# Moving the low-half weight splits of the projection groups from the Pool engine to the Vector engine, as separate delayed steps in the plan

A Trainium2 kernel in raw Bass, reviewed for correctness before it was run.

## The reference

~~~python
import math
import jax, jax.numpy as jnp
from jax import lax
import numpy as np
D_MODEL = 1024
BATCH = 1
SEQ = 512
DEPTH = 1
DEC_BATCH = 1
DEC_SEQ = 256
PAST_LEN = 128
DIL_PAIRS = ((128, 1), (512, 4), (2048, 16))
N_DIL_GROUPS = 3
A_HEADS_PER_GROUP = 4
A_HEADS = N_DIL_GROUPS * A_HEADS_PER_GROUP
A_HEAD_DIM = 64
A_QKV = A_HEADS * A_HEAD_DIM
A_OUT = A_HEADS_PER_GROUP * A_HEAD_DIM
Q_BLOCK = 128
NEG_INF = -1e30
N_REL_BUCKETS = 32
REL_MAX_DISTANCE = 1024
GLA_HEADS = 4
GLA_K_WIDTH = D_MODEL // 2
GLA_V_WIDTH = D_MODEL
GLA_DK = GLA_K_WIDTH // GLA_HEADS
GLA_DV = GLA_V_WIDTH // GLA_HEADS
GATE_RANK = 16
GATE_TAU = 16.0
GLA_CHUNK = 64
N_GROUPS = 4
EXPERTS_PER_GROUP = 8
N_EXPERTS = N_GROUPS * EXPERTS_PER_GROUP
EXPERT_FF = 256
TOP_K_INNER = 2
EPS = 1e-6
SPLITS = (A_QKV, A_QKV, A_QKV, GLA_K_WIDTH, GLA_K_WIDTH, GLA_V_WIDTH, GLA_V_WIDTH, GATE_RANK, GATE_RANK, D_MODEL, D_MODEL)
IN_WIDTH = sum(SPLITS)
kernel_name = 'hybrid_dilated_gla_hmoe_encoder'
def rmsnorm(x, g):
    xf = x.astype(jnp.float32)
    r = xf * lax.rsqrt(jnp.mean(xf * xf, axis=-1, keepdims=True) + EPS)
    return (r * g.astype(jnp.float32)).astype(x.dtype)
def t5_buckets(rel):
    nb = N_REL_BUCKETS // 2
    max_exact = nb // 2
    ret = (rel > 0).astype(np.int64) * nb
    n = np.abs(rel)
    large = max_exact + (np.log(np.maximum(n, 1) / max_exact) / math.log(REL_MAX_DISTANCE / max_exact) * (nb - max_exact)).astype(np.int64)
    large = np.minimum(large, nb - 1)
    return (ret + np.where(n < max_exact, n, large)).astype(np.int32)
def dilated_group_attention(q, k, v, bias, rel):
    B, S, H, Dh = q.shape
    rel_j = jnp.asarray(rel, jnp.int32)
    nblk = S // Q_BLOCK
    q_blocks = q.reshape(B, nblk, Q_BLOCK, H, Dh).swapaxes(0, 1)
    scale = A_HEAD_DIM ** -0.5
    bias_f = bias.astype(jnp.float32)[None, :, None, :]
    def one_block(args):
        i, q_blk = args
        pos = i * Q_BLOCK + jnp.arange(Q_BLOCK, dtype=jnp.int32)
        kpos = pos[:, None] + rel_j[None, :]
        valid = (kpos >= 0) & (kpos < S)
        idx = jnp.clip(kpos, 0, S - 1)
        k_g = k[:, idx]
        v_g = v[:, idx]
        s = jnp.einsum('bqhd,bqjhd->bhqj', q_blk, k_g).astype(jnp.float32) * scale + bias_f
        s = jnp.where(valid[None, None], s, NEG_INF)
        lse = jax.nn.logsumexp(s, axis=-1)
        p = jnp.exp(s - lse[..., None])
        o = jnp.einsum('bhqj,bqjhd->bqhd', p.astype(v.dtype), v_g)
        return o, lse.swapaxes(1, 2)
    o, lse = lax.map(one_block, (jnp.arange(nblk, dtype=jnp.int32), q_blocks))
    o = o.swapaxes(0, 1).reshape(B, S, H, Dh)
    lse = lse.swapaxes(0, 1).reshape(B, S, H)
    return o, lse
def gla_chunked(q, k, v, logg, strict):
    B, S, H, dk = q.shape
    dv = v.shape[-1]
    n = S // GLA_CHUNK
    q, k, v, logg = [t.reshape(B, n, GLA_CHUNK, H, t.shape[-1]) for t in (q, k, v, logg)]
    b = jnp.cumsum(logg, axis=2)
    b_last = b[:, :, -1:]
    q_in = q * jnp.exp(b)
    k_in = k * jnp.exp(-b)
    k_out = k * jnp.exp(b_last - b)
    scores = jnp.einsum('bnihd,bnjhd->bnhij', q_in, k_in)
    mask = jnp.tril(jnp.ones((GLA_CHUNK, GLA_CHUNK), dtype=bool), -1 if strict else 0)
    scores = jnp.where(mask, scores, 0.0)
    o_intra = jnp.einsum('bnhij,bnjhv->bnihv', scores, v)
    def step(state, xs):
        q_c, k_c, v_c, decay_c = xs
        o_c = jnp.einsum('bihd,bhdv->bihv', q_c, state)
        state = decay_c[..., None] * state + jnp.einsum('bjhd,bjhv->bhdv', k_c, v_c)
        return state, o_c
    xs = (q_in.swapaxes(0, 1), k_out.swapaxes(0, 1), v.swapaxes(0, 1), jnp.exp(b_last[:, :, 0]).swapaxes(0, 1))
    state0 = jnp.zeros((B, H, dk, dv), jnp.float32)
    _, o_inter = lax.scan(step, state0, xs)
    return (o_intra + o_inter.swapaxes(0, 1)).reshape(B, S, H, dv)
def hier_moe(h, w_rg, b_rg, w_re, b_re, w_eg, w_eu, w_ed):
    T = h.shape[0]
    g_logits = (h @ w_rg + b_rg).astype(jnp.float32)
    pg = jax.nn.softmax(g_logits, axis=-1)
    pg_top, g_sel = lax.top_k(pg, 1)
    e_logits = (h @ w_re + b_re).astype(jnp.float32).reshape(T, N_GROUPS, EXPERTS_PER_GROUP)
    e_logits = jnp.take_along_axis(e_logits, g_sel[:, :, None], axis=1)[:, 0]
    pe = jax.nn.softmax(e_logits, axis=-1)
    pe_top, e_sel = lax.top_k(pe, TOP_K_INNER)
    pe_top = pe_top / jnp.sum(pe_top, axis=-1, keepdims=True)
    weights = pg_top * pe_top
    gidx = g_sel * EXPERTS_PER_GROUP + e_sel
    gate = jnp.sum(jax.nn.one_hot(gidx, N_EXPERTS, dtype=jnp.float32) * weights[..., None], axis=1).astype(h.dtype)
    out = jnp.zeros_like(h)
    for e in range(N_EXPERTS):
        a = jax.nn.silu(h @ w_eg[e]) * (h @ w_eu[e])
        out = out + gate[:, e:e + 1] * (a @ w_ed[e])
    return out
def encoder_layer(x, norm_mix, w_in, rel_bias, w_gate_f, b_gate_f, w_gate_b, b_gate_b, gla_norm,
                  w_proj_a, w_proj_b, w_out, norm_moe, w_rg, b_rg, w_re, b_re, w_eg, w_eu, w_ed):
    B, S, _ = x.shape
    dt = x.dtype
    h = rmsnorm(x, norm_mix)
    proj = h @ w_in
    split_points = np.cumsum(SPLITS)[:-1].tolist()
    qa, ka, va, qb, kb, vb, og, gf, gb, ma, mb = jnp.split(proj, split_points, axis=-1)
    qa = qa.reshape(B, S, A_HEADS, A_HEAD_DIM)
    ka = ka.reshape(B, S, A_HEADS, A_HEAD_DIM)
    va = va.reshape(B, S, A_HEADS, A_HEAD_DIM)
    outs, lses = [], []
    for g, (win, dil) in enumerate(DIL_PAIRS):
        half = win // (2 * dil)
        rel = dil * np.arange(-half, half + 1)
        bucket = jnp.asarray(t5_buckets(rel))
        hs = slice(g * A_HEADS_PER_GROUP, (g + 1) * A_HEADS_PER_GROUP)
        bias = rel_bias[bucket][:, hs].T
        o, l = dilated_group_attention(qa[:, :, hs], ka[:, :, hs], va[:, :, hs], bias, rel)
        outs.append(o)
        lses.append(l)
    w_grp = jax.nn.softmax(jnp.stack(lses), axis=0)
    oa = jnp.sum(w_grp[..., None].astype(dt) * jnp.stack(outs), axis=0)
    ya = oa.reshape(B, S, A_OUT) @ w_proj_a
    f32 = jnp.float32
    qb = qb.reshape(B, S, GLA_HEADS, GLA_DK).astype(f32) * (GLA_DK ** -0.5)
    kb = kb.reshape(B, S, GLA_HEADS, GLA_DK).astype(f32)
    vb = vb.reshape(B, S, GLA_HEADS, GLA_DV).astype(f32)
    logg_f = (jax.nn.log_sigmoid((gf @ w_gate_f + b_gate_f).astype(f32)) / GATE_TAU).reshape(B, S, GLA_HEADS, GLA_DK)
    logg_b = (jax.nn.log_sigmoid((gb @ w_gate_b + b_gate_b).astype(f32)) / GATE_TAU).reshape(B, S, GLA_HEADS, GLA_DK)
    o_f = gla_chunked(qb, kb, vb, logg_f, False)
    flip = lambda t: jnp.flip(t, axis=1)
    o_b = flip(gla_chunked(flip(qb), flip(kb), flip(vb), flip(logg_b), True))
    ob = rmsnorm(o_f + o_b, gla_norm).reshape(B, S, GLA_V_WIDTH).astype(dt) * jax.nn.silu(og)
    yb = ob @ w_proj_b
    mix = jax.nn.sigmoid(ma) * ya + jax.nn.sigmoid(mb) * yb
    x = x + mix @ w_out
    hm = rmsnorm(x, norm_moe).reshape(B * S, D_MODEL)
    x = x + hier_moe(hm, w_rg, b_rg, w_re, b_re, w_eg, w_eu, w_ed).reshape(B, S, D_MODEL)
    return x
def setup_inputs(seed: int = 0) -> dict:
    key = jax.random.key(seed)
    ks = jax.random.split(key, 24)
    nrm = lambda k, shape, s: jax.random.normal(k, shape, jnp.float32) * s
    L = DEPTH
    return {
        'x_prompt': nrm(ks[0], (BATCH, SEQ, D_MODEL), 1.0),
        'x_sample': nrm(ks[1], (DEC_BATCH, DEC_SEQ, D_MODEL), 1.0),
        'norm_mix': 1.0 + nrm(ks[2], (L, D_MODEL), 0.02),
        'w_in': nrm(ks[3], (L, D_MODEL, IN_WIDTH), D_MODEL ** -0.5),
        'rel_bias': nrm(ks[4], (N_REL_BUCKETS, A_HEADS), 0.5),
        'w_gate_f': nrm(ks[5], (L, GATE_RANK, GLA_K_WIDTH), GATE_RANK ** -0.5),
        'b_gate_f': nrm(ks[6], (L, GLA_K_WIDTH), 0.1),
        'w_gate_b': nrm(ks[7], (L, GATE_RANK, GLA_K_WIDTH), GATE_RANK ** -0.5),
        'b_gate_b': nrm(ks[8], (L, GLA_K_WIDTH), 0.1),
        'gla_norm': 1.0 + nrm(ks[9], (L, GLA_DV), 0.02),
        'w_proj_a': nrm(ks[10], (L, A_OUT, D_MODEL), A_OUT ** -0.5),
        'w_proj_b': nrm(ks[11], (L, GLA_V_WIDTH, D_MODEL), GLA_V_WIDTH ** -0.5),
        'w_out': nrm(ks[12], (L, D_MODEL, D_MODEL), D_MODEL ** -0.5),
        'norm_moe': 1.0 + nrm(ks[13], (L, D_MODEL), 0.02),
        'w_router_group': nrm(ks[14], (L, D_MODEL, N_GROUPS), D_MODEL ** -0.5),
        'b_router_group': nrm(ks[15], (L, N_GROUPS), 0.01),
        'w_router_expert': nrm(ks[16], (L, D_MODEL, N_EXPERTS), D_MODEL ** -0.5),
        'b_router_expert': nrm(ks[17], (L, N_EXPERTS), 0.01),
        'w_exp_gate': nrm(ks[18], (L, N_EXPERTS, D_MODEL, EXPERT_FF), D_MODEL ** -0.5),
        'w_exp_up': nrm(ks[19], (L, N_EXPERTS, D_MODEL, EXPERT_FF), D_MODEL ** -0.5),
        'w_exp_down': nrm(ks[20], (L, N_EXPERTS, EXPERT_FF, D_MODEL), EXPERT_FF ** -0.5),
        'norm_final': 1.0 + nrm(ks[21], (D_MODEL,), 0.02),
    }
def reference(x_prompt, x_sample, norm_mix, w_in, rel_bias, w_gate_f, b_gate_f, w_gate_b, b_gate_b,
              gla_norm, w_proj_a, w_proj_b, w_out, norm_moe, w_router_group, b_router_group,
              w_router_expert, b_router_expert, w_exp_gate, w_exp_up, w_exp_down, norm_final):
    def trunk(x):
        for l in range(DEPTH):
            x = encoder_layer(x, norm_mix[l], w_in[l], rel_bias, w_gate_f[l], b_gate_f[l], w_gate_b[l],
                              b_gate_b[l], gla_norm[l], w_proj_a[l], w_proj_b[l], w_out[l], norm_moe[l],
                              w_router_group[l], b_router_group[l], w_router_expert[l], b_router_expert[l],
                              w_exp_gate[l], w_exp_up[l], w_exp_down[l])
        return rmsnorm(x, norm_final)
    y_prompt = trunk(x_prompt)
    y_sample = trunk(x_sample)
    return (y_prompt, y_sample)
_drawn_inputs = setup_inputs
def setup_inputs(seed=0):
    import zlib
    import numpy as np
    out = dict(_drawn_inputs(seed))
    spreads = {}
    factors = {'gla_norm': 3.179,
     'b_router_group': 53.866,
     'b_router_expert': 10.261,
     'norm_final': 7.541}
    for name, (base, spread) in spreads.items():
        noise = np.random.default_rng([zlib.crc32(name.encode()), seed]).standard_normal(out[name].shape)
        drawn = base * np.exp(spread * noise) if base else spread * noise
        out[name] = __import__('jax').numpy.asarray(drawn.astype(out[name].dtype))
    for name, factor in factors.items():
        out[name] = (out[name] * factor).astype(out[name].dtype)
    return out
~~~

## The kernel before

This version passed the check below.

Parts that the change does not touch are left out, as marked.

~~~python
from contextlib import ExitStack
import concourse.bass as bass
from concourse import mybir
F32, F32R, I32, U32 = mybir.dt.float32, mybir.dt.float32r, mybir.dt.int32, mybir.dt.uint32
ALU = mybir.AluOpType
ACT = mybir.ActivationFunctionType
AX = mybir.AxisListType
P = 128
D = 1024
KD = D // P
S_PROMPT, S_SAMPLE = 512, 256
T = S_PROMPT + S_SAMPLE
NT = T // P
HALF = T // 2
SEQS = ((0, S_PROMPT // P), (S_PROMPT // P, S_SAMPLE // P))
NG = 3
AH = 4
HD = 64
AW = AH * HD
GH = 4
DK, DV = 128, 256
CH = 64
NCH = T // CH
RANK = 16
NE, NGRP, EPG, FF = 32, 4, 8, 256
NR = NGRP + NE
WRING = 3
SGR = 4
OVER = 11
SLOTS = NE + OVER
OEVEN = OVER + OVER % 2
NEG = -1e30
EPS = 1e-6
NBK = 32
VEC = 3 * P
NV = 1 + 2 * (NG - 1)
ROW = AW + 2 * AH
SKIP = 4096
C_QA, C_KA, C_VA = 0, 768, 1536
C_QB, C_KB, C_VB, C_OG = 2304, 2816, 3328, 4352
C_GATE = 5376
C_MA, C_MB = 5408, 6432
BANKS = 8
BT = 3
GW = 256
class Jobs:
    def __init__(self):
        self.by, self.count = [], {"act": 0, "dve": 0}
        self.evac = []
    def new(self, engine):
        self.by.append(engine)
        self.count[engine] += 1
        self.evac.append(self.count[engine])
        return len(self.by) - 1
class Step:
    def __init__(self, kind=None, a=None, b=None, d=None, dest=None, first=None, g=None, h=None, half=None,
                 heads=None, i=None, k=None, ktiles=None, lo=None, n=None, nc=None, q=None, s=None, t=None,
                 u=None, width=None):
        self.kind, self.a, self.b, self.d, self.dest, self.first, self.g = kind, a, b, d, dest, first, g
        self.h, self.half, self.heads, self.i, self.k, self.ktiles, self.lo = h, half, heads, i, k, ktiles, lo
        self.n, self.nc, self.q, self.s, self.t, self.u, self.width = n, nc, q, s, t, u, width
        self.job = self.sc = self.pt = self.pv = self.hi = self.prev = self.seq = None
        self.which = {"kind": kind, "a": a, "d": d, "dest": dest, "first": first, "h": h, "i": i, "s": s}
def interleave(a, b):
    out, j = [], 0
    for i, s in enumerate(a):
        out.append(s)
        while j < len(b) and (j + 1) * len(a) <= (i + 1) * len(b) + len(b) - 1 and j * len(a) < (i + 1) * len(b):
            out.append(b[j])
            j += 1
    return out + b[j:]
def plan():
    steps = []
    S = Step
    def groups():
# ... lines 76 to 82 left out
        for m in range(4):
            g += [("ma", m), ("mb", m), ("pa", m), ("pb", m)]
        g += [("out", m) for m in range(4)]
        return g
    glist = groups()
    gnum = {g: n for n, g in enumerate(glist)}
    def proj(name, idx):
        n = gnum[name, idx]
# ... lines 91 to 93 left out
        elif name == "gate":
            r = [S(kind="ws", g=n, b=0, s=s, dest=(name, idx)) for s in range(2)]
        elif name in ("qkb", "ma", "pa", "mb", "pb"):
            r = [S(kind="ws", g=n, b=b, s=s, dest=(name, idx)) for b in range(2) for s in range(2)]
        elif name == "v" and idx:
            stage = lambda i, half: [S(kind="vst", i=i, half=half, a=idx)] if i < NT else []
            r = stage(0, 0) + stage(0, 1)
            for i in range(NT):
# ... lines 102 to 155 left out
    for i in range(NT + 2):
        if i < NT:
            steps.append(S(kind="mix", i=i))
        if i >= 2:
            steps.append(S(kind="oaT", i=i - 2))
        steps += other[i:i + 1]
    def heavy(h):
        r = [S(kind="kot", h=h, q=q) for q in range(3)]
        for first, n in SEQS:
            nc_ = 2 * n
            r += [S(kind="state", h=h, first=first, nc=nc_, t=t, d=d) for t in range(nc_ - 1) for d in range(2)]
            for t in range(n + 1):
                if t < n:
                    r.append(S(kind="intra", h=h, i=first + t, first=first, n=n))
                if t:
                    r.append(S(kind="o", h=h, i=first + t - 1, first=first, n=n))
        return r
    steps += [S(kind=k, h=0) for k in ("soft", "cumul", "decay", "decay2")] + proj("qkb", 1)
    for h in range(GH):
        r = heavy(h)
        if h + 1 < GH:
            steps += [S(kind="z", h=h + 1, d=d, s=s) for d in range(2) for s in range(2)]
            r = r[0:3] + [S(kind="soft", h=h + 1)] + r[3:13] + [S(kind="cumul", h=h + 1)] + r[13:25] + [S(kind="decay", h=h + 1)] + r[25:]
            steps += interleave(r, proj("vb", h + 1))
            steps.append(S(kind="decay2", h=h + 1))
            steps += proj("qkb", h + 2) if h + 2 < GH else proj("og", 0)
        else:
            steps += interleave(r, proj("og", 1))
    steps.append(S(kind="gstat"))
    obT = lambda h: [S(kind="obT", h=h, i=i) for i in range(NT)]
    for h in (2, 3):
        r = proj("og", h)
        for i in range(NT):
            steps += [r[i], S(kind="ob", h=h, i=i)]
            if i % 2:
                steps.append(S(kind="ob", h=0, i=3 * (h - 2) + i // 2))
        steps += r[NT:]
    steps += interleave([S(kind="ob", h=1, i=i) for i in range(NT)] + obT(0) + obT(1) + obT(2) + obT(3), proj("ma", 0) + proj("mb", 0))
    for m in range(4):
        for name in ("ma", "mb", "pa", "pb") if m else ("pa", "pb"):
            steps += proj(name, m)
            if m == 3 and name == "mb":
                steps += [S(kind="mixT", k=k) for k in range(KD - 2)]
    steps += [S(kind="mixT", k=k) for k in range(KD - 2, KD)]
    steps += proj("out", 0) + proj("out", 1)
    r2, r3 = proj("out", 2), proj("out", 3)
    h2T = lambda i: [S(kind="h2T", i=i, half=h) for h in range(2)]
    for i in range(NT):
        steps.append(r2[i])
        if i >= 2:
            steps.append(S(kind="router", i=i - 2))
        if i == BT + 1:
            steps.append(S(kind="route", i=0))
        elif i == BT + 2:
            steps.append(S(kind="rank", i=0))
        steps += [r3[i], S(kind="norm2", i=i)]
        if i:
            steps += h2T(i - 1)
    steps += [S(kind="router", i=NT - 2)] + h2T(NT - 1) + [S(kind="router", i=NT - 1)]
    steps += [S(kind="route", i=1), S(kind="rank", i=1), S(kind="table")]
    jobs = Jobs()
    act_evacuates = {"q", "k", "v", "gate", "qkb", "vb", "og", "ma", "mb"}
    last_of_group = {}
    for s in steps:
        if s.kind in ("ws", "ts"):
            s.job = jobs.new("act" if s.dest[0] in act_evacuates else "dve")
            last_of_group[s.g] = s.job
        elif s.kind in ("vec", "pv", "z", "kot", "h2T"):
            s.job = jobs.new("act")
        elif s.kind in ("hT", "sc", "oaT", "state", "intra", "o", "obT", "router", "rank", "table"):
            s.job = jobs.new("dve")
        elif s.kind == "pt":
            s.job = jobs.new("act" if s.u.n % 2 else "dve")
        if s.kind == "sc":
            s.u.sc = s.job
        elif s.kind == "pt":
            s.u.pt = s.job
        elif s.kind == "pv":
            s.u.pv = s.job
    n = 0
    for s in steps:
        if s.kind in ("hT", "oaT", "obT"):
            n += 1
            s.hi = n
    for s in steps:
        if s.kind == "vst":
            s.seq = 2 * (NT * (s.a - 1) + s.i) + s.half
    prev = {}
    for s in steps:
        if s.kind == "state":
            s.prev = prev.get(s.d)
            prev[s.d] = s.job
    for n, s in enumerate([s for s in steps if s.kind == "o"]):
        s.seq = n
    for n, s in enumerate([s for s in steps if s.kind == "ob"]):
        s.seq = n
    for n, s in enumerate([s for s in steps if s.kind == "intra"]):
        s.seq = n
    return steps, glist, gnum, flat, jobs, last_of_group
def build(nc, A, outs):
    steps, glist, gnum, units, jobs, last_of_group = plan()
    NU = len(units)
    full = steps
# ... lines 259 to 263 left out
    with ctx:
        BASE = 16512
        KB = 1024
        def at(name, shape, dtype, kb):
            off = BASE + int(kb * KB)
            size = 4
            for x in shape[1:]:
                size *= x
            assert off + size <= 229344, (name, off + size)
            return nc.alloc_sbuf_tensor_at(name, shape, dtype, offset=off)
        small = [0]
        def const(name, shape, dtype=F32):
# ... lines 276 to 416 left out
        KHALF = KD // 2
        SHARES = ("front", "back", "down")
# ... lines 419 to 433 left out
        psum = [ctx.enter_context(nc.psum_tensor(f"bank{b}", [P, 512], F32)) for b in range(BANKS)]
        bank = lambda job: psum[job % BANKS]
        vec_d = nc.dram_tensor("vec_d", (NV * AH, VEC), F32, kind="Internal").ap()
        rep_d = nc.dram_tensor("rep_d", (NV * AH * P, VEC), F32, kind="Internal").ap()
        att_d = nc.dram_tensor("att_d", (2 * T, ROW), F32, kind="Internal").ap()
        h2_d = nc.dram_tensor("h2_d", (T, D), F32, kind="Internal").ap()
        y_d = nc.dram_tensor("y_d", (2 * T, D), F32, kind="Internal").ap()
        def sem(name):
            return ctx.enter_context(nc.semaphore(name))
# ... lines 443 to 484 left out
        B_XT, B_GU, B_AT, B_Y = (0, 1), (2, 3), (4, 7), (5, 6)
        LOOPED = 4
        FIRST, TURN = 2, 2 * WRING
# ... lines 488 to 520 left out
        def evac_sem(job):
            return act_evac if jobs.by[job] == "act" else dve_evac
        MAX, SUM = slice(AW, AW + AH), slice(AW + AH, ROW)
        def by_class(dst, src, half):
            parts = []
            for first, n in SEQS:
                lo, hi = max(first * P, half * HALF), min((first + n) * P, (half + 1) * HALF)
                if lo < hi:
                    u0, cnt = (lo - first * P) // n, (hi - lo) // n
                    d = dst[:, first * P:(first + n) * P].rearrange("p (r u) -> p r u", r=n)
                    parts.append((d[:, :, u0:u0 + cnt],
                                  src[:, lo - half * HALF:hi - half * HALF].rearrange("p (u r) -> p r u", r=n)))
            return parts
        def class_tokens(x, s):
            first, n = SEQS[0] if s.i < SEQS[1][0] else SEQS[1]
            ks = slice(KD // 2 * s.half, KD // 2 * (s.half + 1))
            return x[:, ks, first * P:(first + n) * P].rearrange("p k (u r) -> p k r u", r=n)[:, :, s.i - first, :].bitcast(F32)
        v_tiles = [s.job for s in steps if s.kind == "ts" and s.dest[0] == "v" and s.dest[1]]
        def stage_free(who, eng, s):
# ... lines 540 to 543 left out
        def x_rows(i):
            if i < S_PROMPT // P:
                return A["x_prompt"][0, i * P:(i + 1) * P, :]
            i -= S_PROMPT // P
            return A["x_sample"][0, i * P:(i + 1) * P, :]
        def bcast(ap1d, n):
            return bass.AP(ap1d.tensor, ap1d.offset, [[0, P], [1, n]])
        def group_parts(g):
            name, a = glist[g]
            w_in = A["w_in"][0]
            cols = {"q": C_QA, "k": C_KA, "v": C_VA, "vb": C_VB, "og": C_OG, "ma": C_MA, "mb": C_MB}
            if name in cols:
                return [(w_in[:, cols[name] + GW * a:cols[name] + GW * (a + 1)], KD, 0, GW)]
            if name == "gate":
                return [(w_in[:, C_GATE:C_GATE + 2 * RANK], KD, 0, 2 * RANK)]
            if name == "qkb":
                return [(w_in[:, C_QB + DK * a:C_QB + DK * (a + 1)], KD, 0, DK),
                        (w_in[:, C_KB + DK * a:C_KB + DK * (a + 1)], KD, DK, DK)]
            src = {"pa": A["w_proj_a"], "pb": A["w_proj_b"], "out": A["w_out"]}[name][0]
            return [(src[:, GW * a:GW * (a + 1)], 2 if name == "pa" else KD, 0, GW)]
        raw_value = {}
        total = [0, 0]
        for g in range(len(glist)):
            total[g % 2] += 16 * len(group_parts(g))
            raw_value[g] = total[g % 2]
        def group_shape(g):
            name, _ = glist[g]
            return (2 if name == "pa" else KD), (2 * RANK if name == "gate" else GW)
        def dve_splits(g):
            return g == 0 or glist[g - 1][0] == "pa"
        block = ctx.enter_context(nc.Block())
        @block.sync
        def _(sp):
            E_ = "sp"
            sp.dma_start(onehot[:, :, :], A["const_buckets"].rearrange("b (a n) -> b a n", a=NV)).then_inc(rel_in, 16)
            sp.dma_start(relx[0:NBK, :], A["rel_bias"]).then_inc(rel_in, 16)
            sp.dma_start(xin[:, 0, :], x_rows(0)).then_inc(x_in[0], 16)
            sp.dma_start(g_mix[:, :], bcast(A["norm_mix"], D)).then_inc(gmix_in, 16)
            for i in range(1, NT):
                sp.dma_start(xin[:, i, :], x_rows(i)).then_inc(x_in[i], 16)
            def replicate_vectors():
                need(sp, E_, act_evac, jobs.evac[find(kind="vec")[-1].job])
                sp.dma_start(vec_d.rearrange("(a h) n -> h a n", a=NV), vecs[:, :, :]).then_inc(vec_out, 16)
                sp.wait_ge(vec_out, 16)
                sp.dma_start(bass.AP(rep_d.tensor, 0, [[P * VEC, NV * AH], [VEC, P], [1, VEC]]),
                             bass.AP(vec_d.tensor, 0, [[VEC, NV * AH], [0, P], [1, VEC]])).then_inc(rep_out, 16)
            def bias_tables():
                sp.wait_ge(rep_out, 16)
                for v in range(NV):
                    out, width = (table[0][:, :, :], 2 * P) if v == 0 else (table[1 + (v - 1) // 2][:, (v - 1) % 2, :, :], P)
                    sp.dma_start(out, bass.AP(rep_d.tensor, v * AH * P * VEC + P - 1,
                                              [[VEC - 1, P], [P * VEC, AH], [1, width]])).then_inc(table_in, 16)
                for d, name in enumerate(("b_gate_f", "b_gate_b")):
                    sp.dma_start(gate_bias[:, d, :], A[name][0].rearrange("(h p) -> p h", p=P),
                                 allow_slow_non_contiguous=True).then_inc(small_in, 16)
            for s in steps:
                if s.kind == "w":
                    for g in (0, 1) if s.g == 0 else (s.g + 1,) if s.g + 1 < len(glist) else ():
                        if g >= 2:
                            need(sp, E_, wlo_done, g - 1)
                        for src, kb, c0, n in group_parts(g):
                            sp.dma_start(raw[:, g % 2, 0:kb, c0:c0 + n],
                                         src.rearrange("(k p) n -> p k n", p=P)).then_inc(raw_in[g % 2], 16)
                    if s.g == 0:
                        replicate_vectors()
                    elif s.g == 2:
                        bias_tables()
                if s.kind == "natural":
                    a = s.a
                    last = [u for u in units if u.a == a and u.i == s.i][-1]
# ... lines 614 to 637 left out
            def load(which, expert, e, r):
                for x in which:
                    if not (isinstance(e, int) and e < WRING):
                        sp.wait_ge(y_mm if x == "down" else gu_mm, e - WRING + 1 if r is not None else e)
                    slot = r or 0
                    sp.dma_start(m_raw[x][slot], src[x][:, bass.ds(expert, 1), :, :].rearrange("p e k n -> p (e k) n"))\
# ... lines 644 to 647 left out
            load(kinds, 1, 1, 1)
            sp.wait_ge(mm, len(jobs.by))
            evac_done(sp, E_, find(kind="table")[0].job)
            sp.dma_start(g_fin[:, :], bcast(A["norm_final"], D)).then_inc(gfin_in, 16)
# ... lines 652 to 674 left out
        def _(pool):
            E_ = "pool"
# ... lines 677 to 686 left out
            link(pool.memset(mask_f[:, :], 1))
            link(pool.memset(mask_b[:, :], 1))
            link(pool.affine_select(out=mask_f[:, :], in_=mask_f[:, :], compare_op=ALU.is_ge, fill=0,
                                    base=0, pattern=[[1, P]], channel_multiplier=-1))
            link(pool.affine_select(out=mask_b[:, :], in_=mask_b[:, :], compare_op=ALU.is_ge, fill=0,
                                    base=-1, pattern=[[-1, P]], channel_multiplier=1))
            link(pool.memset(mask_f[0:CH, CH:P], 0))
            link(pool.memset(mask_b[CH:P, 0:CH], 0))
            link(pool.memset(scan_mask[:, :], 1.0))
            link(pool.memset(scan_mask[:, :].rearrange("p (c t) -> p c t", t=CH)[:, :, 0:1], 0.0))
            pool.memset(scan_mask[:, 0:1], 0.0).then_inc(consts, 1)
            pool.wait_ge(consts, 2)
            pads, gs, mls = [0], [0], [0]
            for s in steps:
                if s.kind == "w":
                    gs[0] = s.g + 1
                    g = s.g
                    if g == 2:
                        need(pool, E_, mm, last_hT + 1)
                        need(pool, E_, dve_evac, jobs.evac[last_hT])
                        need(pool, E_, wlo_done, g)
                        link(pool.memset(pad[:, :, 0:CH], 0.0))
                        pool.memset(pad[:, :, 3 * P - CH:3 * P], 0.0).then_inc(pad_zero, 1)
                        pads[0] = 1
                    if dve_splits(g):
                        continue
                    kb, n = group_shape(g)
                    need(pool, E_, whi_done, g + 1)
                    need(pool, E_, wlo_done, g)
                    need(pool, E_, mlo_done, mls[0])
                    need(pool, E_, pad_zero, pads[0])
                    pool.tensor_tensor(w_lo[:, g % 2, 0:kb, 0:n], raw[:, g % 2, 0:kb, 0:n],
                                       w_hi[:, g % 2, 0:kb, 0:n].bitcast(F32), ALU.subtract).then_inc(wlo_done, 1)
                elif s.kind == "comb" or (s.kind == "cumul" and s.h + 1 < GH):
                    h = 0 if s.kind == "comb" else s.h + 1
                    if h == 0:
                        need(pool, E_, mm, units[-1].sc + 1)
                        need(pool, E_, wlo_done, gs[0])
                        link(pool.memset(wgate[:, :, :], 0.0))
                        link(pool.memset(ptg[:, :, :], 0.0))
                    else:
                        need(pool, E_, mm, find(kind="z", h=h - 1)[-1].job + 1)
                    pool.dma_start(wgate[0:RANK, 0, :], A["w_gate_f"][0][:, h * DK:(h + 1) * DK]).then_inc(wg_in, 16)
                    pool.dma_start(wgate[RANK:2 * RANK, 1, :], A["w_gate_b"][0][:, h * DK:(h + 1) * DK]).then_inc(wg_in, 16)
                elif s.kind == "gstat":
                    need(pool, E_, mm, find(kind="o")[-1].job + 1)
                    pool.dma_start(g_gla[:, :], bcast(A["gla_norm"], DV)).then_inc(ggla_in, 16)
                elif s.kind == "mixT" and s.k < KD - 2:
                    need(pool, E_, wlo_done, gs[0])
                    need(pool, E_, mlo_done, s.k)
                    mls[0] = s.k + 1
                    need(pool, E_, mhi_done, s.k + 1)
                    pool.tensor_tensor(mT_lo[:, s.k, :], mixf[:, s.k, :], mT_hi[:, s.k, :].bitcast(F32),
                                       ALU.subtract).then_inc(mlo_done, 1)
                elif s.kind == "norm2" and s.i == 0:
                    need(pool, E_, wlo_done, gs[0])
                    need(pool, E_, mlo_done, KD)
                    link(pool.memset(m_x[:, :, :], 0.0))
                    link(pool.memset(ones[:, :], 1.0))
# ... lines 746 to 759 left out
            def take_idx(e, p, ring):
                if not (isinstance(e, int) and e < ring):
                    pool.wait_ge(xt_mm, e + (1 - ring))
                pool.tensor_copy(x_idx[:, p:p + 1], slot_xy[:, 0, bass.ds(e, 1)]).then_inc(x_copied, 1)
# ... lines 764 to 769 left out
            def scatter(e, p, k):
                if not (isinstance(k, int) and k == 0):
                    pool.wait_ge(y_out[p], k * 16)
                pool.tensor_copy(y_idx[:, p:p + 1], slot_xy[:, 1, bass.ds(e, 1)]).then_inc(y_copied, 1)
# ... lines 774 to 798 left out
        def _(act):
            E_ = "act"
# ... lines 801 to 811 left out
            for s in steps:
                k = s.kind
                if k == "w":
# ... lines 815 to 817 left out
                    if g >= 2:
                        need(act, E_, mm, last_of_group[g - 2] + 1)
                    act.activation(w_hi[:, g % 2, 0:kb, 0:n], raw[:, g % 2, 0:kb, 0:n], ACT.Copy).then_inc(whi_done, 1)
                elif k == "vst":
                    stage_free(act, E_, s)
# ... lines 823 to 995 left out
            def result(e, p, k):
                act.wait_ge(y_mm, e + 1)
                if not (isinstance(k, int) and k == 0):
                    act.wait_ge(y_out[p], k * 16)
                for half in range(2):
# ... lines 1001 to 1009 left out
            def tile(e, p, k, r, u):
                silu(e, p, 2)
                if ahead(e, 2):
                    hi_weights("front", e + 2, p, 2, *later(r, u, 2))
                if not first(e):
                    result(e - 1, 1 - p, k - (1 - p))
                if ahead(e, 2):
                    hi_weights("back", e + 2, p, 2, *later(r, u, 2))
                hi_a(e, p, 2)
                if ahead(e, 2):
                    hi_x(e + 2, p, 2)
                if ahead(e, 1) and not first(e):
                    hi_weights("down", e + 1, 1 - p, 2, *later(r, u, 1))
            first_tiles(act.Fori, tile)
# ... lines 1024 to 1030 left out
                result(e, 0, k)
            beyond(act, beyond_tile)
            for i in range(NT):
                act.wait_ge(sum_done, i + 1)
                act.activation(junk3[:, :], x1[:, i, :], ACT.Square, accum_out=ss[:, i:i + 1]).then_inc(sq3, 1)
                act.wait_ge(sq3, i + 1)
                act.activation(std[:, i:i + 1], ss[:, i:i + 1], ACT.Sqrt, scale=1.0 / D, bias=eps[:, 0:1]).then_inc(std3, 1)
        @block.tensor
        def _(pe):
            E_ = "pe"
            def claim(s):
                if s.job >= BANKS:
                    evac_done(pe, E_, s.job - BANKS)
            def product3(out, pairs, split=None):
                n = len(pairs)
                for j, (l_hi, l_lo, r_hi, r_lo) in enumerate(pairs):
                    if split is not None:
                        need(pe, E_, split, j + 1)
                    pe.matmul(out, l_hi, r_hi, start=j == 0, stop=False)
                    pe.matmul(out, l_hi, r_lo, start=False, stop=False)
                    ins = pe.matmul(out, l_lo, r_hi, start=False, stop=j == n - 1)
                return ins
            for s in steps:
                k = s.kind
                if k in ("w", "vst", "norm", "natural", "comb", "mix", "soft", "cumul", "decay", "decay2", "ob", "gstat", "mixT", "norm2", "route"):
                    continue
                claim(s)
                b_ = bank(s.job)
                if k == "vec":
                    need(pe, E_, rel_in, 32)
                    need(pe, E_, consts, 1)
                    ins = pe.matmul(b_[0:AH, 0:VEC], relx[:, (s.a + 1) // 2 * AH:((s.a + 1) // 2 + 1) * AH], onehot[:, s.a, :],
                                    start=True, stop=True)
                elif k == "hT":
                    need(pe, E_, consts, 2)
                    need(pe, E_, xn_done, s.i + 1)
                    for c in range(4):
                        ins = pe.transpose(b_[:, c * P:(c + 1) * P],
                                           xin[:, s.i, (4 * s.half + c) * P:(4 * s.half + c + 1) * P], ident[:, :])
                elif k in ("ws", "ts"):
                    g, (name, a) = s.g, s.dest
                    kb, n = group_shape(g)
                    need(pe, E_, wlo_done, g + 1)
                    x_hi, x_lo = {"pa": (oaT_hi, oaT_lo), "pb": (obT_hi, obT_lo), "out": (mT_hi, mT_lo)}\
                        .get(name, (hT_hi, hT_lo))
                    if name == "pa":
                        evac_done(pe, E_, find(kind="oaT")[-1].job)
                    elif name == "pb":
                        evac_done(pe, E_, find(kind="obT")[-1].job)
                    elif name != "out":
                        evac_done(pe, E_, last_hT)
                    if k == "ws":
                        m = min(P, n)
                        tok = slice(s.s * HALF, (s.s + 1) * HALF)
                        ins = product3(b_[0:m, 0:HALF],
                                       [(w_hi[:, g % 2, j, s.b * P:s.b * P + m], w_lo[:, g % 2, j, s.b * P:s.b * P + m],
                                         x_hi[:, j, tok], x_lo[:, j, tok]) for j in range(kb)])
                    elif name == "v" and a:
                        for j in range(KD):
# ... lines 1090 to 1093 left out
                            l_hi, l_lo = vst_hi[:, half, jj, :], vst_lo[:, half, jj, :]
                            pe.matmul(b_[:, 0:GW], l_hi, w_hi[:, g % 2, j, :], start=j == 0, stop=False)
                            pe.matmul(b_[:, 0:GW], l_hi, w_lo[:, g % 2, j, :], start=False, stop=False)
                            ins = pe.matmul(b_[:, 0:GW], l_lo, w_hi[:, g % 2, j, :], start=False, stop=j == KD - 1)
                            if jj == KD // 2 - 1 and half == 0:
                                ins.then_inc(v_half, 1)
                    else:
                        tok = slice(s.i * P, (s.i + 1) * P)
                        ins = product3(b_[:, 0:GW],
                                       [(x_hi[:, j, tok], x_lo[:, j, tok], w_hi[:, g % 2, j, :], w_lo[:, g % 2, j, :])
                                        for j in range(kb)], split=mlo_done if name == "out" else None)
                elif k == "sc":
                    u = s.u
                    evac_done(pe, E_, last_of_group[gnum["k", u.a]])
                    k0 = P * (u.i - 1) + CH + u.lo if u.a == 0 else u.first * P
                    for hh, h in enumerate(u.heads):
                        rows = slice(HD * (h % 2), HD * (h % 2) + HD)
                        ins = pe.matmul(b_[:, hh * u.width:(hh + 1) * u.width],
# ... lines 1112 to 1277 left out
        def _(dve):
            E_ = "dve"
# ... lines 1280 to 1289 left out
            lanes = lambda m, n: iota_row[:, 0:n].rearrange("p (o n) -> p o n", o=1).broadcast_to([P, m, n])
            pairs = lambda x: x[:, :, :, :].rearrange("p i j n -> p (i j) n")
            of = lambda b: slice(2 * BT * b, 2 * BT * (b + 1))
            spread = lambda x, n: x.rearrange("p i (j o) -> p (i j) o", o=1).broadcast_to([P, 2 * x.shape[1], n])
            twice = lambda x, n: x.rearrange("p m (o n) -> p m o n", o=1).broadcast_to([P, x.shape[1], 2, n])
            across = lambda x, n: x.rearrange("p m (a o) -> p m a o", o=1).broadcast_to([P, x.shape[1], 2, n])
            halves = lambda x, n: x[:, 0:2 * n].rearrange("p (a n) -> p a n", n=n)
            for s in steps:
                k = s.kind
                if k == "ob":
                    h, i = s.h, s.i
                    x = o_gla[:, i, h * DV:(h + 1) * DV]
                    link(dve.scalar_tensor_tensor(x, x, grstd[:, i, h:h + 1], g_gla[:, :], ALU.mult, ALU.mult))
                    evac_done(dve, E_, find(kind="ts", dest=("og", h), i=i)[0].job)
                    gate = og_kept[h][:, i, :] if h < 2 else sg[:, (NT * (h - 2) + i) % SGR, :]
                    dve.tensor_tensor(x, x, gate, ALU.mult).then_inc(ob_done, 1)
                    continue
                if s.job is not None:
                    if jobs.by[s.job] != "dve":
                        continue
                    b_ = bank(s.job)
                if k == "vst":
                    stage_free(dve, E_, s)
                    dve.tensor_copy(vst_lo[:, s.half, :, :], class_tokens(hT_lo, s)).then_inc(vst_lo_done, 1)
                elif k == "w" and dve_splits(s.g):
                    g = s.g
                    kb, n = group_shape(g)
                    need(dve, E_, whi_done, g + 1)
                    if g:
                        need(dve, E_, wlo_done, g)
                    dve.tensor_tensor(w_lo[:, g % 2, 0:kb, 0:n], raw[:, g % 2, 0:kb, 0:n],
                                      w_hi[:, g % 2, 0:kb, 0:n].bitcast(F32), ALU.subtract).then_inc(wlo_done, 1)
                elif k == "mixT" and s.k >= KD - 2:
                    need(dve, E_, mhi_done, s.k + 1)
                    need(dve, E_, mlo_done, s.k)
                    dve.tensor_tensor(mT_lo[:, s.k, :], mixf[:, s.k, :], mT_hi[:, s.k, :].bitcast(F32),
                                      ALU.subtract).then_inc(mlo_done, 1)
                elif k == "norm":
                    i = s.i
                    need(dve, E_, sq_done, i + 1)
                    dve.tensor_scalar(rstd[:, i:i + 1], ss[:, i:i + 1], 1.0 / D, EPS, ALU.mult, ALU.add).then_inc(var_done, 1)
                    need(dve, E_, std_done, i + 1)
                    link(dve.reciprocal(rstd[:, i:i + 1], std[:, i:i + 1]))
                    need(dve, E_, gmix_in, 16)
                    dve.scalar_tensor_tensor(xin[:, i, :], xin[:, i, :], rstd[:, i:i + 1], g_mix[:, :],
                                             ALU.mult, ALU.mult).then_inc(xn_done, 1)
                elif k in ("hT", "oaT", "obT"):
                    need(dve, E_, hi_done, s.hi)
                    if k == "hT":
# ... lines 1339 to 1344 left out
                    dve.tensor_tensor(lo[:, ks, tok], b_[:, 0:n].rearrange("p (k t) -> p k t", t=P),
                                      hi[:, ks, tok].bitcast(F32), ALU.subtract).then_inc(dve_evac, 1)
                elif k in ("ws", "ts"):
                    name, a = s.dest
                    need(dve, E_, mm, s.job + 1)
                    if name == "pa":
                        tok = slice(s.s * HALF, (s.s + 1) * HALF)
                        evac_done(dve, E_, last_of_group[gnum["ma", a]])
                        dve.tensor_tensor(sga[:, s.b, tok], sga[:, s.b, tok], b_[:, 0:HALF], ALU.mult).then_inc(dve_evac, 1)
                    elif name == "pb":
                        tok = slice(s.s * HALF, (s.s + 1) * HALF)
                        evac_done(dve, E_, last_of_group[gnum["mb", a]])
                        evac_done(dve, E_, last_of_group[gnum["pa", a]])
                        link(dve.tensor_tensor(sgb[:, s.b, tok], sgb[:, s.b, tok], b_[:, 0:HALF], ALU.mult))
                        dve.tensor_tensor(mixf[:, 2 * a + s.b, tok], sga[:, s.b, tok], sgb[:, s.b, tok],
# ... lines 1360 to 1364 left out
                elif k == "sc":
# ... lines 1366 to 1368 left out
                    if u.n >= 3:
                        need(dve, E_, mm, units[u.n - 3].pt + 1)
                    for hh, h in enumerate(u.heads):
                        cols = slice(hh * u.width, (hh + 1) * u.width)
                        bias = (table[0][:, h, u.lo:u.lo + u.width] if u.a == 0 else
# ... lines 1374 to 1426 left out
                elif k == "decay2":
# ... lines 1428 to 1435 left out
                    for d in range(2):
# ... lines 1437 to 1441 left out
                        dve.tensor_tensor(chunks(et[:, d, :]), b[:, :, at_:at_ + 1].broadcast_to([P, NCH, CH]), b,
                                          ALU.subtract).then_inc(dd, 1)
                    for d in range(2):
                        need(dve, E_, e3, 2 * h + d + 1)
# ... lines 1446 to 1577 left out
            def gates_in():
                dve.tensor_tensor(ex[:, :, :], l_grp[:, :, :], top[:, :, 0:1].broadcast_to([P, NT, 8]),
                                  ALU.subtract).then_inc(route_neg, 1)
                dve.tensor_tensor(ratio[:, :], top2[:, :, 1], top2[:, :, 0], ALU.subtract).then_inc(route_neg2, 1)
            def gates():
                dve.wait_ge(route_exp, 1)
# ... lines 1584 to 1590 left out
            def lo_weights(x, e, p, r):
                dve.wait_ge(w_hi_done[x], e + 1)
                dve.tensor_tensor(m_lo[x][r], m_raw[x][r], m_hi[x][:, p].bitcast(F32),
                                  ALU.subtract).then_inc(w_lo_done[x], 1)
            def lo_x(e, p):
                dve.wait_ge(xt_hi, e + 1)
# ... lines 1597 to 1606 left out
            def lo_a(e, p):
                dve.wait_ge(at_hi, e + 1)
                dve.tensor_tensor(m_aT_lo[:, p, :, :], psum[B_AT[p]][:, 0:2 * P].rearrange("p (k t) -> p k t", t=P),
                                  m_aT_hi[:, p, :, :].bitcast(F32), ALU.subtract).then_inc(at_lo, 1)
            lo_weights("front", 0, 0, 0)
            lo_weights("back", 0, 0, 0)
# ... lines 1613 to 1675 left out
INPUTS = ["x_prompt", "x_sample", "norm_mix", "w_in", "rel_bias", "w_gate_f", "b_gate_f", "w_gate_b", "b_gate_b",
          "gla_norm", "w_proj_a", "w_proj_b", "w_out", "norm_moe", "w_router_group", "b_router_group",
          "w_router_expert", "b_router_expert", "w_exp_gate", "w_exp_up", "w_exp_down", "norm_final"]
def kernel(**inputs):
# ... lines 1680 to 1685 left out
    A = {name: nc.dram_tensor(f"in_{name}", a.shape, mybir.dt.from_np(a.dtype), kind="ExternalInput").ap()
         for name, a in arrays.items()}
    outs = [nc.dram_tensor(f"y_{name}", (1, rows, D), F32, kind="ExternalOutput").ap()
# ... lines 1689 to 1693 left out
~~~

## The change

Each projection weight group is split into a float32r high half, made by the Scalar engine, and a remainder `raw - w_hi`. The change takes every remainder off the Pool engine, where most of them ran, and gives them all to the Vector engine. A new `w_lo` step is placed `LO_BEHIND` working steps after its `w` step, so the Vector engine does not stall at once on `whi_done` and can do evacuations first. Groups 0 and 1 keep their split directly after `w`, and `dve_splits` is no longer needed.

~~~diff
--- before.py
+++ after.py
@@ -40,8 +40,9 @@
 C_QB, C_KB, C_VB, C_OG = 2304, 2816, 3328, 4352
 C_GATE = 5376
 C_MA, C_MB = 5408, 6432
 BANKS = 8
+LO_BEHIND = 3
 BT = 3
 GW = 256
 class Jobs:
     def __init__(self):
@@ -212,8 +213,15 @@
         if i:
             steps += h2T(i - 1)
     steps += [S(kind="router", i=NT - 2)] + h2T(NT - 1) + [S(kind="router", i=NT - 1)]
     steps += [S(kind="route", i=1), S(kind="rank", i=1), S(kind="table")]
+    held = []
+    for n, s in enumerate(steps):
+        if s.kind == "w":
+            behind = [m for m in range(n + 1, len(steps)) if steps[m].kind not in ("natural", "w")]
+            held.append((behind[LO_BEHIND - 1] + 1 if s.g > 1 else n + 1, s.g))
+    for n, g in reversed(held):
+        steps.insert(n, S(kind="w_lo", g=g))
     jobs = Jobs()
     act_evacuates = {"q", "k", "v", "gate", "qkb", "vb", "og", "ma", "mb"}
     last_of_group = {}
     for s in steps:
@@ -568,10 +576,8 @@
             raw_value[g] = total[g % 2]
         def group_shape(g):
             name, _ = glist[g]
             return (2 if name == "pa" else KD), (2 * RANK if name == "gate" else GW)
-        def dve_splits(g):
-            return g == 0 or glist[g - 1][0] == "pa"
         block = ctx.enter_context(nc.Block())
         @block.sync
         def _(sp):
             E_ = "sp"
@@ -707,17 +713,8 @@
                         need(pool, E_, wlo_done, g)
                         link(pool.memset(pad[:, :, 0:CH], 0.0))
                         pool.memset(pad[:, :, 3 * P - CH:3 * P], 0.0).then_inc(pad_zero, 1)
                         pads[0] = 1
-                    if dve_splits(g):
-                        continue
-                    kb, n = group_shape(g)
-                    need(pool, E_, whi_done, g + 1)
-                    need(pool, E_, wlo_done, g)
-                    need(pool, E_, mlo_done, mls[0])
-                    need(pool, E_, pad_zero, pads[0])
-                    pool.tensor_tensor(w_lo[:, g % 2, 0:kb, 0:n], raw[:, g % 2, 0:kb, 0:n],
-                                       w_hi[:, g % 2, 0:kb, 0:n].bitcast(F32), ALU.subtract).then_inc(wlo_done, 1)
                 elif s.kind == "comb" or (s.kind == "cumul" and s.h + 1 < GH):
                     h = 0 if s.kind == "comb" else s.h + 1
                     if h == 0:
                         need(pool, E_, mm, units[-1].sc + 1)
@@ -1051,9 +1048,9 @@
                     ins = pe.matmul(out, l_lo, r_hi, start=False, stop=j == n - 1)
                 return ins
             for s in steps:
                 k = s.kind
-                if k in ("w", "vst", "norm", "natural", "comb", "mix", "soft", "cumul", "decay", "decay2", "ob", "gstat", "mixT", "norm2", "route"):
+                if k in ("w", "vst", "norm", "natural", "comb", "mix", "soft", "cumul", "decay", "decay2", "ob", "gstat", "mixT", "norm2", "route", "w_lo"):
                     continue
                 claim(s)
                 b_ = bank(s.job)
                 if k == "vec":
@@ -1310,9 +1307,9 @@
                     b_ = bank(s.job)
                 if k == "vst":
                     stage_free(dve, E_, s)
                     dve.tensor_copy(vst_lo[:, s.half, :, :], class_tokens(hT_lo, s)).then_inc(vst_lo_done, 1)
-                elif k == "w" and dve_splits(s.g):
+                elif k == "w_lo":
                     g = s.g
                     kb, n = group_shape(g)
                     need(dve, E_, whi_done, g + 1)
                     if g:
~~~

## The check

The check is the build for the chip, then a run in the instruction-level simulator with its race detector on. The run must end, and the outputs must be finite and agree with the reference within bounds. The ways it can end:

A. it passes
B. a data race: two accesses to the same memory (SBUF, PSUM or DRAM) that nothing orders, a PSUM bank conflict among them
C. a semaphore race: a wait that different increments can meet, or an increment or clear that is not ordered with a wait and can change what the wait sees
D. deadlock or hang: instructions wait on each other for ever, whether the build finds the cycle, the simulator stops, or the run times out
E. NaN or inf turns up in an output or on the way
F. wrong values: finite, but they differ from the reference by more than the check allows
G. a read of memory that was never written or still holds another tile's data, or an access out of bounds
H. the build refuses the kernel: no space, an operand or instruction that the hardware rules do not allow, or a check of the builder such as low-precision accumulation
I. the chip stops the program with an error

## The review, before the run

**Where `w` sits.** The body of `proj` is partly hidden, so its place is inferred.
- ACT writes `w_hi` for group g only after `need(act, E_, mm, last_of_group[g - 2] + 1)`.
- The `og` loop takes `r[i]` for six tiles and then `steps += r[NT:]`, so that list has something after its six tiles.
- The last loop uses exactly `r2[i]` and `r3[i]` for six tiles and drops nothing.

All three fit `w(n + 2)` appended to the end of `proj(n)`. The `w` for out 3 then closes `proj("out", 1)`.

**Order on the Vector engine (least trust).** The Trainium skill's PSUM page says the Vector queue is strict FIFO. A `w_lo` step must therefore stand before any DVE step that waits for a matmul of its own group. Three steps of delay are safe when group g-1 runs whole before group g.
- `ma`, `mb`, `pa` and `pb` have four tiles each, so where the group before follows the `w` directly and is not interleaved, `w_lo` lands after the third tile of that group.
- out 1: the steps behind its `w` are `mixT` 6, `mixT` 7 and out 0 tile 0. Safe.
- out 2: the steps are out 1 tiles 0 to 2. Safe.
- `gate` has only two tiles, so the following group's `w_lo` may land after that group's first tile. That tile is ACT-evacuated, so DVE passes over it. Safe.
- out 3: groups out 2 and out 3 are interleaved by `steps.append(r2[i])` and `steps += [r3[i], S(kind="norm2", i=i)]`. At i = 0 there is no router step. The three steps behind `w` are `r2[0]`, `r3[0]` and `norm2` 0, so `w_lo` for out 3 goes in after `norm2` 0.

"out" is not in `act_evacuates`, so DVE evacuates `r3[0]` and first does `need(dve, E_, mm, s.job + 1)`. PE runs that tile only after `need(pe, E_, wlo_done, g + 1)`. The widths give 42 groups, so out 3 is g = 41 and PE needs 42. The count is 41, and the 42nd increment stands behind DVE's evacuation of `r3[0]`. PE waits for DVE and DVE waits for PE. Pool also stops, at `norm2` 0, on `need(pool, E_, wlo_done, gs[0])`. Previously Pool made this split at the `w` step, independently of DVE's position.

The cycle disappears only if that `w` stands at least two tiles before the end of `proj("out", 1)`. The `og` loop speaks against that.

**Reuse of `w_lo` and `w_hi`.** DVE waits for `whi_done` at g + 1. ACT raises it after the last matmul of group g-2, so both halves of slot g % 2 are free. Safe.

**Reuse of `raw`.** SP waits `need(sp, E_, wlo_done, g - 1)` before reloading the slot. Each group still raises `wlo_done` once. Safe.

**Semaphore `wlo_done`.** It now has one producer, in group order, with `need(dve, E_, wlo_done, g)` before each later split. No mixed increments.

**Pool after the removal.** The memsets of `pad`, `wgate` and `m_x` keep their explicit `wlo_done` waits, now met by DVE. For `mixT` 0 to 5, Pool may wait for pb 3's split, placed after `mixT` 2. DVE has no work in those steps, so it reaches that split. The dropped `pad_zero` and `mlo_done` waits were on Pool's own work. A hidden reader that inferred Pool's progress from `wlo_done` is possible but not visible.

**Other engines.** PE's skip list includes `w_lo`. The step has no job, so bank numbering is unchanged. Insertion runs in reverse, so the earlier indices stay valid.

**Operands and numerics.** It is the same fp32 subtraction with the same shapes, and DVE already ran it for `pb`. No new memory is allocated and nothing unwritten is read.

Chances: A 11, B 3, C 1, D 81, E 1, F 1, G 1, H 1, I 0.

Forecast: D.

## The result

The version deadlocked.

~~~text
DeadlockException: Deadlock detected!
simulate(): machine quiescent with 47 timeline(s) still parked — deadlock:
  core 0 I-10703: parked on SemWait { wait: SyncWait { sync_type: semaphore, id: 119, ant_name: Some("mm"), wait_mode: sem_ge_imm, wait_value: Some(533), wait_reg: None }, receive_overhead_ns: 7 }
  core 0 I-10705: parked on DeviceAcquire { device: Engine { engine: DVE, component: WAIT_STAGE }, role: OTHER, parts: DeviceParts { mask: 65535, mode: 0 } }
  core 0 I-10707: parked on DeviceAcquire { device: Engine { engine: DVE, component: WAIT_STAGE }, role: OTHER, parts: DeviceParts { mask: 65535, mode: 0 } }
  core 0 I-10709: parked on DeviceAcquire { device: Engine { engine: DVE, component: WAIT_STAGE }, role: OTHER, parts: DeviceParts { mask: 65535, mode: 0 } }
  core 0 I-11347: parked on DeviceAcquire { device: Engine { engine: Activation, component: WAIT_STAGE }, role: OTHER, parts: DeviceParts { mask: 65535, mode: 0 } }
  core 0 I-2093: parked on DeviceAcquire { device: Engine { engine: Activation, component: WAIT_STAGE }, role: OTHER, parts: DeviceParts { mask: 65535, mode: 0 } }
  core 0 I-2093: parked on SemWait { wait: SyncWait { sync_type: semaphore, id: 121, ant_name: Some("dve_evac"), wait_mode: sem_ge_imm, wait_value: Some(288), wait_reg: None }, receive_overhead_ns: 8 }
  core 0 I-2095: parked on DeviceAcquire { device: Engine { engine: Activation, component: WAIT_STAGE }, role: OTHER, parts: DeviceParts { mask: 65535, mode: 0 } }
  core 0 I-2097: parked on DeviceAcquire { device: Engine { engine: Activation, component: WAIT_STAGE }, role: OTHER, parts: DeviceParts { mask: 65535, mode: 0 } }
  core 0 I-353: parked on SemWait { wait: SyncWait { sync_type: semaphore, id: 119, ant_name: Some("mm"), wait_mode: sem_ge_imm, wait_value: Some(556), wait_reg: None }, receive_overhead_ns: 0 }
  core 0 I-635: parked on SemWait { wait: SyncWait { sync_type: semaphore, id: 123, ant_name: Some("wlo_done"), wait_mode: sem_ge_imm, wait_value: Some(42), wait_reg: None }, receive_overhead_ns: 8 }
  core 0 I-8033: parked on DeviceAcquire { device: Engine { engine: PE, component: WAIT_STAGE }, role: OTHER, parts: DeviceParts { mask: 65535, mode: 0 } }
  core 0 I-8033: parked on SemWait { wait: SyncWait { sync_type: semaphore, id: 123, ant_name: Some("wlo_done"), wait_mode: sem_ge_imm, wait_value: Some(42), wait_reg: None }, receive_overhead_ns: 29 }
  core 0 I-8034: parked on DeviceAcquire { device: Engine { engine: PE, component: WAIT_STAGE }, role: OTHER, parts: DeviceParts { mask: 65535, mode: 0 } }
[cut]
~~~

## The repair

A later version passed the same check. Against the failing version:

~~~diff
--- before.py
+++ after.py
@@ -212,19 +212,19 @@
         steps += [r3[i], S(kind="norm2", i=i)]
         if i:
             steps += h2T(i - 1)
     steps += [S(kind="router", i=NT - 2)] + h2T(NT - 1) + [S(kind="router", i=NT - 1)]
     steps += [S(kind="route", i=1), S(kind="rank", i=1), S(kind="table")]
     held = []
     for n, s in enumerate(steps):
         if s.kind == "w":
             behind = [m for m in range(n + 1, len(steps)) if steps[m].kind not in ("natural", "w")]
-            held.append((behind[LO_BEHIND - 1] + 1 if s.g > 1 else n + 1, s.g))
+            held.append((behind[LO_BEHIND - 1] + 1 if 1 < s.g <= gnum["out", 0] else n + 1, s.g))
     for n, g in reversed(held):
         steps.insert(n, S(kind="w_lo", g=g))
     jobs = Jobs()
     act_evacuates = {"q", "k", "v", "gate", "qkb", "vb", "og", "ma", "mb"}
     last_of_group = {}
     for s in steps:
         if s.kind in ("ws", "ts"):
             s.job = jobs.new("act" if s.dest[0] in act_evacuates else "dve")
             last_of_group[s.g] = s.job
~~~

## Why

**The fault.** Two pieces of code meet. `held.append((behind[LO_BEHIND - 1] + 1 if s.g > 1 else n + 1, s.g))` moves each later split to behind the third countable step after its `w`. `elif k == "w_lo":` makes the Vector engine do that split in its own in-order stream. This is safe only if no DVE step passed over on the way needs a matmul of the same group.

That fails for group 41, `("out", 3)`. The groups are 3 each of q, k and v, one gate, 4 each of qkb, vb and og, 16 of ma/mb/pa/pb and 4 of out, 42 in all. In the loop that starts `r2, r3 = proj("out", 2), proj("out", 3)`, trip 0 emits `r2[0]`, `r3[0]` and `norm2` 0. If `w` 41 ends `proj("out", 1)`, these are the three steps counted, so the split follows `norm2` 0.

**Code order.**
- DVE: evacuation of `r2[0]`; evacuation of `r3[0]`, waiting on `need(dve, E_, mm, s.job + 1)`; `norm2` 0; then the split that raises `wlo_done` to 42.
- PE: `r2[0]`, then `r3[0]` behind `need(pe, E_, wlo_done, g + 1)`, with g + 1 = 42.

So DVE waits for PE's `r3[0]`, and PE waits for an increment that stands later in DVE's own stream. `wlo_done` has no other producer after the change.

**The message.** I-8033, on PE, waits for `wlo_done` 42. I-10703 waits for `mm` 533, and the next instructions are parked behind DVE's wait stage. From `r3[0]` to `r3[5]` the plan counts 23 jobs. If 533 is the end of `r3[0]`, the end of `r3[5]` is 556, exactly the value I-353 waits for. That wait's line is left out, and its low number suggests the sync engine.

I-2093, on Activation, waits for `dve_evac` 288. Jobs evacuated by DVE up to and including `r3[0]` number 216 outside the attention units. The remaining 72 fit 48 units, with 48 `sc` and 24 `pt`; the unit list is left out. I-635 fits Pool's `need(pool, E_, wlo_done, gs[0])` at `norm2` 0. These are bystanders of the two-engine cycle.

**Before the change** Pool made this split at its `w` step. Its own waits there were for `whi_done`, earlier splits and work of its own; none of them was on DVE's evacuation of `r3[0]`.

**The repair.** The bound becomes `1 < s.g <= gnum["out", 0]`, with `gnum["out", 0]` = 38. Groups 39, 40 and 41 are therefore split directly after `w`. Group 41's split now stands ahead of both `r2[0]` and `r3[0]`. It waits for `whi_done` 42, which ACT raises after the last matmul of group 39 (`out` 1). The evacuations that group needs are earlier in DVE's stream. This removes the cycle itself and does not merely silence the check.

The move for groups 39 and 40 is not needed for this deadlock. The failing run reached `mm` 532, past `r2[0]`, which needs `wlo_done` 41, so their delayed splits had already run. Exempting only group 41 should be enough (not run).

**Not settled.** The line of `proj` that places `w` is left out. The run shows that split 41 lay behind DVE's evacuation of `r3[0]`; whether it came directly after it or after `norm2` 0 is inferred.

## On a chip

Yes, it would hang on a chip too: PE and the Vector engine wait on real semaphores that nobody else raises, and the Trainium skill's PSUM page says the Vector queue is strict FIFO. The skill's page on debugging hangs names unsatisfiable semaphore waits as a cause of hangs; this version was not run on a chip.

## The review in hindsight

The review named the cause and the letter. The deciding step was to ask, for the groups it listed, which DVE step lies between `w` and `w_lo`, and to single out the interleaved loop: "The three steps behind `w` are `r2[0]`, `r3[0]` and `norm2` 0". It then checked that "out" is not in `act_evacuates`, so that DVE itself blocks on `r3[0]`, and it put the number 42 on PE's wait. The tool printed that number.

The place of `w` was an inference from how the lists are consumed (`steps += r[NT:]` against exactly six entries of `r2` and `r3`). The review said so and stated what would undo the forecast. Its verdicts that out 1 and out 2 are safe were borne out: the run passed both groups' splits. Its remark that Pool also stops at `norm2` 0 fits the second wait on `wlo_done` 42.

## What to carry to other kernels

When work moves from one engine's stream to another's, list what the new engine waits for ahead of it. If any of those waits depends on the moved work's own result, the in-order stream locks. A delay counted in steps must be checked at every place where groups are interleaved, because the first consumer of the next group can then fall inside the delay. Check also which engine evacuates that consumer: here DVE skips ACT-evacuated tiles, but blocks on its own.
